# A change to a kernel

A Trainium2 kernel in raw Bass. Each change is traced through the code before it is run; then its result is given, and at the end why.

## The inputs

From the reference program:

~~~python
D_MODEL = 1024
BATCH = 1
SEQ = 256
DEPTH = 1
HEAD_DIM = 64
D_MIX = D_MODEL
GDN_HEADS = (D_MIX // 2) // HEAD_DIM
GDN_WIDTH = GDN_HEADS * HEAD_DIM
SWA_Q_HEADS = (D_MIX - GDN_WIDTH) // HEAD_DIM
SWA_KV_HEADS = 2
SWA_GROUP = SWA_Q_HEADS // SWA_KV_HEADS
SWA_WIDTH = SWA_Q_HEADS * HEAD_DIM
SWA_KV_WIDTH = SWA_KV_HEADS * HEAD_DIM
WINDOW = 128
CONV_WIDTH = 4
CHUNK = 64
D_FF = ((8 * D_MODEL // 3 + 255) // 256) * 256
PROJ_WIDTH = 4 * GDN_WIDTH + 2 * GDN_HEADS + SWA_WIDTH + 2 * SWA_KV_WIDTH
EPS = 1e-6
DEPTH_2 = 2
N_MIXERS = 2
N_HEADS = 16
HEAD_DIM_2 = D_MODEL // N_HEADS
CONV_WIDTH_2 = 3
BRANCHES = ((128, 1), (512, 4), (2048, 16))
NUM_BUCKETS = 32
MAX_DISTANCE = 2048
D_FF_2 = ((8 * D_MODEL // 3 + 255) // 256) * 256
NEG_INF = -1e30
_drawn_inputs = setup_inputs
def setup_inputs(seed=0):
    out = dict(first_inputs(seed))
    for name, value in second_inputs(seed + 1).items():
        if name != "x":
            out[name + "_2"] = value
    return out
def setup_inputs(seed=0):
    import zlib
    import numpy as np
    out = dict(_drawn_inputs(seed))
    spreads = {}
    factors = {'q_norm_w': 3.393, 'k_norm_w': 3.835, 'rel_bias_2': 3.025, 'sinks': 6.881}
    for name, (base, spread) in spreads.items():
        noise = np.random.default_rng([zlib.crc32(name.encode()), seed]).standard_normal(out[name].shape)
        drawn = base * np.exp(spread * noise) if base else spread * noise
        out[name] = __import__('jax').numpy.asarray(drawn.astype(out[name].dtype))
    for name, factor in factors.items():
        out[name] = (out[name] * factor).astype(out[name].dtype)
    return out
~~~

## The kernel

This version passes the check below. Parts that the changes do not touch are left out, as marked.

~~~python
from contextlib import ExitStack
import numpy as np
import concourse.bass as bass
from concourse import mybir
F32, F32R = mybir.dt.float32, mybir.dt.float32r
ALU, ACT, AX = mybir.AluOpType, mybir.ActivationFunctionType, mybir.AxisListType
P = 128
T = 256
TT = T // P
HALF = P // 2
D = 1024
KD = D // P
# ... lines 13 to 18 left out
RING = 3
# ... lines 20 to 24 left out
EARLY_BLOCKS = 1
W_IN, W_OUT = 0, 11
FFN_BASE = [15, 64, 113]
CONV_BASE, CONV_OUT = 48, 60
QKV_BASE, ATT_OUT = 97, 109
N_WEIGHTS = 146
MOD_START = (0, 8, 16, 20, 24)
MOD_COLS = (0, 2048, 4096, 5120)
MOD_TOTAL = MOD_START[-1]
LOOP_W = 14
MOD_AT = ((0, 8), (9, 1), (10, 1), (W_OUT, 1 + EARLY_BLOCKS), (W_OUT + 2, 2), (LOOP_W, 7 - EARLY_BLOCKS)) + tuple((FFN_BASE[0] + 3 * j + 2, 1) for j in (2, 3, 4, 5))
def raw_index(w):
    return w + sum(n for at, n in MOD_AT if at <= w)
STREAM_ORDER = [(raw_index(w), "w", w) for w in range(N_WEIGHTS)]
STREAM_ORDER += list(zip([r for r in range(N_WEIGHTS + MOD_TOTAL) if r not in {q for q, _, _ in STREAM_ORDER}],
                         ["mod"] * MOD_TOTAL, range(MOD_TOTAL)))
STREAM_ORDER.sort()
GATES_LAST = {6: 8, 7: 9, 8: 10, 9: 6, 10: 7}
ROW_OF = {(kind, n): r for r, kind, n in STREAM_ORDER}
LOADS = [(kind, n, ROW_OF[kind, GATES_LAST.get(n, n) if kind == "w" else n])
         for _, kind, n in STREAM_ORDER if kind == "w" or n >= MOD_START[1]]
LOAD_AT = {(kind, n): i for i, (kind, n, _) in enumerate(LOADS)}
# ... lines 47 to 50 left out
def gate_block(f, j):
    return FFN_BASE[f] + max(3 * j - 1, 0)
def down_block(f, j):
    return FFN_BASE[f] + 3 * j + (4 if j < JF - 1 else 2)
def steps_of_pe():
    at, n = {}, 0
    for w in range(FFN_BASE[0]):
        n += 1
        at[w] = n
# ... lines 60 to 79 left out
    at = {w: w % 3 for w in range(FFN_BASE[0])}
# ... lines 81 to 90 left out
CONSTS = dict(ident=P, headsel=2, ones=1, flip=P, tri=P, future=P, levels=(NEXP + 1) * P, alibi=384)
# ... lines 92 to 94 left out
    out, at = {}, 0
# ... lines 96 to 100 left out
N_FIRST = C_AT["ones"][1]
V_AT, N_VEC = columns(VECS)
BIG_LIST = [(n, "dve") for n in ("kb01", "kb23", "q01", "q23")] + [("eg", "act")] \
# ... lines 104 to 109 stand in the diff
    def __init__(self, new):
        self.x_lower_loaded = new("x_lower_loaded")
        self.x_upper_loaded = new("x_upper_loaded")
# ... lines 113 to 176 left out
        self.head_squared = new("head_squared")
        self.head_sums = new("head_sums")
        self.head_inv = new("head_inv")
        self.head_rms = new("head_rms")
        self.coef_ready = new("coef_ready")
        self.big_ready = new("big_ready")
        self.big_read_dve = new("big_read_dve")
        self.big_read_act = new("big_read_act")
# ... lines 185 to 188 left out
        self.xt_ready = new("xt_ready")
        self.x_copied = new("x_copied")
# ... lines 191 to 195 left out
        self.xtr_ready = new("xtr_ready")
        self.xc_ready = new("xc_ready")
        self.below_ready = new("below_ready")
# ... lines 199 to 223 left out
        self.v_ready = new("v_ready")
        self.scores_ready = new("scores_ready")
# ... lines 226 to 232 stand in the diff
        self.pv_hi = new("pv_hi")
        self.pv_lo = new("pv_lo")
# ... lines 235 to 247 left out
def build(nc, stream, x_in, consts_in, vectors_in, gab_in, t5_onehot, t5_log, rel_bias, out):
    t5_scratch = nc.dram_tensor("t5_scratch", (16, 384), F32, kind="Internal")
    with ExitStack() as ctx:
# ... lines 251 to 282 left out
        h_hi, h_lo = normed(0)
# ... lines 284 to 289 left out
        ident, tri, future, headsel, ones = (const(n) for n in ("ident", "tri", "future", "headsel", "ones"))
        level_mask = [consts[:, C_AT["levels"][0] + P * i:C_AT["levels"][0] + P * (i + 1)] for i in range(NEXP + 1)]
        with ExitStack() as one:
# ... lines 293 to 299 left out
            AT, X, qkT, XT = (p1(n, [P, 4, 4 * P]) for n in ("AT", "X_inv", "qkT", "XT"))
# ... lines 301 to 314 left out
            ss = p1("swa_stat", [P, 3, TT * 10])
# ... lines 316 to 318 left out
        sc1 = nt[:, 0:6, :].rearrange("p a b -> p (a b)").rearrange("p (h c) -> p h c", h=4)
# ... lines 320 to 340 left out
        sc_other = inv_b[:, 320:1856].rearrange("p (h c) -> p h c", h=4)
# ... lines 342 to 366 left out
        A = [acc[:, 512 * i:512 * (i + 1)] for i in range(4)]
        B = [ctx.enter_context(nc.psum_tensor(f"bank{i}", [P, 512], F32)) for i in range(4, 8)]
        STAT = B[2]
        mod_bank = [STAT, B[3], B[2], B[3]]
        conv_banks = [[b[:, :] for b in B[0:3]], A[0:3]]
# ... lines 372 to 378 stand in the diff
            v = block.rearrange("p (c two) -> p c two", two=2)
            return v[:, :, 0], v[:, :, 1]
# ... lines 381 to 388 left out
        def blocks_of(buf, p):
            return buf[:, 2 * p:2 * p + 2, :].rearrange("p g (i c) -> p (g i) c", c=P)
# ... lines 391 to 397 stand in the diff
        shift2 = mods[:, 24:32]
        gate1, gate2 = mods[:, 16:24], mods[:, 40:48]
# ... lines 400 to 422 left out
        def _(sp):
            def load(i):
                if i >= RING:
                    kind, n, _ = LOADS[i - RING]
# ... lines 427 to 457 left out
        def _(pool):
# ... lines 459 to 462 left out
            pool.tensor_copy(second_ident[:, :].rearrange("p (o n) -> p n o", o=2),
                             second_by_offset(ident.unsqueeze(1), 1)[:, 0]).then_inc(s.pool_zeroed, 1)
# ... lines 465 to 468 left out
            pool.wait_ge(s.head_rms, 1)
# ... lines 470 to 475 left out
            for gi in range(4):
                pool.wait_ge(s.big_read_dve, big_reads(BIG_INDEX[f"kk{gi}"], "dve"))
# ... lines 478 to 506 left out
        def _(act):
            steps = [0]
            def link(ins):
                steps[0] += 1
                ins.then_inc(s.act_step, 1)
                act.wait_ge(s.act_step, steps[0])
# ... lines 513 to 518 left out
            def hi(w):
                r = weight_load(w)
                act.wait_ge(raw_landed[r % RING], (r // RING + 1) * 16)
                if FORMER[w] is not None:
                    act.wait_ge(s.block_used, STEP[FORMER[w]])
                act.activation(high_of(w), raw_of(r), ACT.Copy).then_inc(s.hi_ready, 1)
# ... lines 525 to 532 left out
            def root(n):
                act.wait_ge(s.inv_ready, n + 1)
                act.activation(rms[:, :], inv[:, :], ACT.Sqrt).then_inc(s.rms_ready, 1)
                if n in (2, 4):
                    act.wait_ge(s.rstd_ready, ROWED.index(n) + 1)
                    act.activation(rrow[:, :], B[3][:, 256:512], ACT.Copy).then_inc(s.row_copied, 1)
            def h_high(n, ks=range(KD)):
                for k in ks:
# ... lines 541 to 543 left out
                    else:
                        act.activation(normed(n)[0][:, k, :], nt[:, k, :], ACT.Copy).then_inc(s.h_hi_ready, 1)
# ... lines 546 to 552 left out
            def mod_rows_copy(half, u):
                act.wait_ge(s.ada_used, 4 * half + 2 * u + 2)
                act.activation(mod_rows[half][u], B[u][:, :], ACT.Copy).then_inc(s.rows_copied, 1)
# ... lines 556 to 558 left out
            for q in range(4):
                act.activation(high_of(0)[:, 2 * q:2 * q + 2, :], raw_of(r)[:, 2 * q:2 * q + 2, :], ACT.Copy).then_inc(s.first_hi, 1)
# ... lines 561 to 566 left out
            act.activation(gab_wh[:, :], gab_w[:, :], ACT.Copy).then_inc(s.gab_hi, 1)
# ... lines 568 to 571 left out
            def feature(w):
                act.wait_ge(s.conv_done, w + 1)
                act.activation(dest[w], cacc.rearrange("p (a b) -> p a b", a=2), ACT.Silu).then_inc(s.feature_ready, 1)
                if w < 4:
                    act.wait_ge(s.feature_ready, w + 1)
                    act.activation(head_sq[w].rearrange("p (a b) -> p a b", a=2), dest[w], ACT.Square).then_inc(s.head_squared, 1)
            for w in range(6):
# ... lines 579 to 584 left out
                act.activation(pad[:, :, 3:259], A[w % 4].rearrange("p (a b) -> p a b", a=2), ACT.Copy).then_inc(s.pad_ready, 1)
                if w:
                    feature(w - 1)
                if w == 0:
                    act.wait_ge(s.gab_product, 1)
                    act.activation(gabT, B[0][0:16, 0:T], ACT.Copy).then_inc(s.gab_copied, 1)
# ... lines 591 to 598 left out
            def window_queries(w):
                act.wait_ge(s.block_used, w + 1)
                act.activation(qs[:, 2 * (w - 6):2 * (w - 6) + 2, :], two(A[w % 4]), ACT.Copy).then_inc(s.proj_evac, 1)
                act.activation(head_sq[w - 2], A[w % 4], ACT.Square).then_inc(s.head_squared, 1)
            def gates(w):
                act.wait_ge(s.block_used, w + 1)
                act.activation(zT[:, 2 * (w - 9):2 * (w - 9) + 2, :], two(A[w % 4]), ACT.Copy).then_inc(s.proj_evac, 1)
            hi(8)
            feature(5)
            window_queries(6)
            act.wait_ge(s.head_inv, 1)
            act.activation(hs[:, 2, :], hs[:, 1, :], ACT.Sqrt).then_inc(s.head_rms, 1)
            hi(9)
# ... lines 612 to 614 left out
            hi(10)
            act.wait_ge(s.block_used, 9)
            act.activation(ks[:, :], A[0][:, 0:256], ACT.Copy).then_inc(s.proj_evac, 1)
            act.activation(swa_vT, A[0][:, 256:512], ACT.Copy).then_inc(s.proj_evac, 1)
            act.activation(head_sq[6][:, 0:256], A[0][:, 0:256], ACT.Square).then_inc(s.head_squared, 1)
            act.wait_ge(s.big_ready, BIG_INDEX["eg"] + 1)
            act.activation(eg.rearrange("p a b -> p (a b)"), big("eg")[:, :], ACT.Exp).then_inc(s.big_read_act, 1)
# ... lines 622 to 635 stand in the diff
                for hh in hhs:
                    for part, (c0, c1) in enumerate(((0, 256), (256, 384))):
                        act.activation(sc[:, hh, c0:c1], sc[:, hh, c0:c1], ACT.Exp,
                                       bias=st[:, 1, 2 * hh + part:2 * hh + part + 1],
# ... lines 640 to 645 stand in the diff
                for hh in range(4):
                    act.wait_ge(s.ptrans_ready, 4 * a + hh + 1)
                    act.activation(pT[:, hh, :], bank[hh][:, 0:384], ACT.Copy).then_inc(s.ptrans_copied, 1)
            def pv_high(a, bank, dst):
                act.wait_ge(s.pv_ready, a + 1)
                act.activation(dst, bank.rearrange("p (a b) -> p a b", a=2), ACT.Copy).then_inc(s.pv_hi, 1)
            def compact_copy(l, p):
                act.wait_ge(s.xc_ready, 2 * (l - 1) + p + 1)
                act.activation(XC[:, p, :], B[2 + p][:, :], ACT.Copy).then_inc(s.xc_copied, 1)
            def below_copy(l, p):
                act.wait_ge(s.p_ready, 2 * (l - 1) + p + 1)
                act.activation(Pm[:, p, :], B[p][:, 0:256], ACT.Copy).then_inc(s.p_copied, 1)
            def corner_copy(p):
                act.wait_ge(s.p_ready, 2 * (NEXP - 1) + p + 1)
                act.activation(Pm6[p], B[p][HALF:P, :], ACT.Copy).then_inc(s.corner_copied, 1)
            def full_copy(n, gi, bank):
                act.wait_ge(s.xf_ready, n)
                act.activation(X[:, gi, :], bank[:, :], ACT.Copy).then_inc(s.xf_copied, 1)
            for gi in range(4):
                act.wait_ge(s.xtr_ready, gi + 1)
                act.activation(X[:, gi, :].rearrange("p (i lo hi) -> p i lo hi", lo=4, hi=32),
                               big(f"tr{gi}")[:, :].rearrange("p (i hi lo) -> p i lo hi", lo=4, hi=32), ACT.Copy).then_inc(s.x_copied, 1)
            for l in range(1, NEXP):
# ... lines 669 to 680 stand in the diff
            full_copy(2, 2, B[3])
            full_copy(3, 1, B[0])
            full_copy(4, 3, B[1])
            probs_copy(1, A, pT1)
            pv_high(1, A[0], h_hi[:, 6:8, :])
            act.wait_ge(s.u_ready, 1)
            act.activation(u0, B[0][:, :], ACT.Copy).then_inc(s.u_copied, 1)
            act.wait_ge(s.proj_evac, 6)
            act.activation(zT[:, :, :], zT[:, :, :], ACT.Silu).then_inc(s.gates_ready, 1)
            act.wait_ge(s.o0_ready, 1)
            for par in range(2):
                rows = slice(64 * par, 64 * par + 64)
                act.activation(oT[rows, :, 0:P], B[2 + par][rows, :].rearrange("p (a b) -> p a b", a=4), ACT.Copy).then_inc(s.o_copied, 1)
            act.wait_ge(s.vn_ready, 1)
            act.activation(vn, B[0][:, :], ACT.Copy).then_inc(s.vn_copied, 1)
            act.wait_ge(s.o1_ready, 1)
            for par in range(2):
                rows = slice(64 * par, 64 * par + 64)
                act.activation(oT[rows, :, P:T], B[par][rows, :].rearrange("p (a b) -> p a b", a=4), ACT.Copy).then_inc(s.o_copied, 1)
# ... lines 700 to 702 left out
            act.activation(os_[:, 2, :], os_[:, 1, :], ACT.Sqrt).then_inc(s.o_rms, 1)
            for i in range(2):
                act.wait_ge(s.o_gated, i + 1)
                act.activation(h_hi[:, 2 * i:2 * i + 2, :], oT[:, 2 * i:2 * i + 2, :], ACT.Copy).then_inc(s.o_hi_done, 1)
# ... lines 707 to 709 left out
            def silu(f, j, t):
# ... lines 711 to 713 left out
                act.activation(sg[:, T * t:T * t + T], B[t][:, 0:256], ACT.Silu,
                               scale=rms[:, t:t + 1] if f else 1.0).then_inc(s.silu_ready, 1)
            def hid_high(f, j):
                act.wait_ge(s.ht_ready, JF * f + j + 1)
                act.activation(hid_parts(j)[0].rearrange("p a b -> p (a b)"), B[2][:, :], ACT.Copy).then_inc(s.hid_hi_ready, 1)
            def spread(f, half):
                act.wait_ge(s.bc_ready, f + half + 1)
                act.activation(along[:, 512 * half:512 * half + 512], B[3][:, :], ACT.Copy).then_inc(s.bc_copied, 1)
# ... lines 722 to 727 left out
            def turn(n):
                link(act.activation(root_tmp[:, :], ones, ACT.Sqrt))
                for k in range(KD):
                    act.wait_ge(s.x_turned, 4 * (n - 2) + k // 2 + 1)
                    act.activation(normed(n)[0][:, k, :], turned(n, k), ACT.Identity, scale=norm_scale[n][:, k:k + 1]).then_inc(s.h_hi_ready, 1)
# ... lines 733 to 737 left out
            def ffn(f, following):
# ... lines 739 to 744 left out
                for j in range(JF):
# ... lines 746 to 748 left out
                    if f + j == 0:
                        act.wait_ge(s.h_lo_ready, 8 * 2)
                        for i, (c, t) in enumerate(BY_FEATURES):
                            act.wait_ge(s.xt_psum, i + 1)
                            act.activation(xt[:, t, 512 * c:512 * c + 512], A[2 * c + t], ACT.Copy).then_inc(s.xt_copied, 1)
# ... lines 754 to 771 left out
            for i in range(4):
# ... lines 773 to 779 left out
                act.activation(o_hi[:, 2 * i:2 * i + 2, :], yb, ACT.Copy).then_inc(s.by_hi, 1)
# ... lines 781 to 785 left out
            for i in range(5):
# ... lines 787 to 793 left out
                if i < 4:
# ... lines 795 to 797 left out
                    for t in range(TT):
                        act.activation(v2[:, i % 2, t, :], A[2][:, 256 * t:256 * t + 256], ACT.Copy, scale=rms[:, t:t + 1]).then_inc(s.v_scaled, 1)
# ... lines 800 to 807 left out
            for i, (c, t) in enumerate(BY_TOKENS):
                square_piece(6, i, c, t)
                if c:
                    act.wait_ge(s.fin_inv, t + 1)
                    act.activation(rms[:, t:t + 1], inv[:, t:t + 1], ACT.Sqrt).then_inc(s.fin_rms, 1)
            for i, (c, t) in enumerate(BY_TOKENS[0:3]):
                act.wait_ge(s.y_turned, i + 1)
                act.activation(stage[:, 4 * c:4 * c + 4, P * t:P * t + P], Bs[(2, 3, 0)[i]].rearrange("p (k c) -> p k c", k=4),
                               ACT.Copy).then_inc(s.staged_act, 1)
        @block.vector
        def _(dve):
            steps = [0]
            def link(ins):
                steps[0] += 1
                ins.then_inc(s.dve_step, 1)
                dve.wait_ge(s.dve_step, steps[0])
            def lo(w):
                dve.wait_ge(s.hi_ready, w)
                dve.tensor_tensor(low_of(w), raw_of(weight_load(w)), high_of(w), ALU.subtract).then_inc(s.lo_ready, 1)
            def accumulate(m):
                r = mod_load(m)
                part = max(i for i in range(4) if MOD_START[i] <= m)
                k = m - MOD_START[part]
                mod_acc = mod_accs[part]
                dve.wait_ge(raw_landed[r % RING], 16 * (r // RING + 1))
                if k:
                    dve.wait_ge(s.mod_accumulated, m - MOD_START[1])
                if part < 2:
                    new = mod_acc_first if k < FIRST_BLOCKS else mod_acc
                    old = mod_acc_first if k <= FIRST_BLOCKS else mod_acc
                    if k == 0:
                        dve.tensor_scalar(new, raw[:, r % RING, :], c_act[:, 0:1], None, ALU.mult).then_inc(s.mod_accumulated, 1)
                    else:
                        dve.scalar_tensor_tensor(out=new, in0=raw[:, r % RING, :], scalar=c_act[:, k:k + 1],
                                                 in1=old, op0=ALU.mult, op1=ALU.add).then_inc(s.mod_accumulated, 1)
                    return
                lower, upper = raw[:, r % RING, 0:BLOCK // 2], raw[:, r % RING, BLOCK // 2:]
                if k == 0:
                    link(dve.tensor_scalar(mod_acc, lower, c_act[:, 0:1], None, ALU.mult))
                else:
                    link(dve.scalar_tensor_tensor(out=mod_acc, in0=lower, scalar=c_act[:, 2 * k:2 * k + 1],
                                                  in1=mod_acc, op0=ALU.mult, op1=ALU.add))
                dve.scalar_tensor_tensor(out=mod_acc, in0=upper, scalar=c_act[:, 2 * k + 1:2 * k + 2],
                                         in1=mod_acc, op0=ALU.mult, op1=ALU.add).then_inc(s.mod_accumulated, 1)
            def modulation(part):
                dve.wait_ge(s.mod_summed, part)
# ... lines 854 to 862 left out
            def inverse_mean(n):
                dve.wait_ge(s.sumsq_ready, n + 1)
                link(dve.tensor_scalar(ms[:, :], B[3][:, 0:TT], 1.0 / D, EPS, ALU.mult, ALU.add))
                dve.reciprocal(inv[:, :], ms[:, :]).then_inc(s.inv_ready, 1)
# ... lines 867 to 869 left out
            def first_low(k):
                dve.wait_ge(s.h_hi_ready, k + 1)
                dve.tensor_tensor(h_lo[:, k, :], nt[:, k, :], h_hi[:, k, :], ALU.subtract).then_inc(s.h_lo_ready, 1)
# ... lines 873 to 915 left out
            def first_lows(quarters):
                r = weight_load(0)
                for q in quarters:
                    part = slice(2 * q, 2 * q + 2)
# ... lines 920 to 994 left out
            def big_read(name, ins):
                assert ("dve" == BIG_LIST[BIG_INDEX[name]][1])
                ins.then_inc(s.big_read_dve, 1)
            def wait_big(name):
                dve.wait_ge(s.big_ready, BIG_INDEX[name] + 1)
            def wait_read(name):
                dve.wait_ge(s.big_read_dve, big_reads(BIG_INDEX[name], "dve"))
# ... lines 1002 to 1009 left out
            dve.reciprocal(hs[:, 1, :], hs[:, 0, :]).then_inc(s.head_inv, 1)
            lo(9)
            hsv = hs[:, 2, :].rearrange("p (t c) -> p t c", t=TT)
            dve.wait_ge(s.head_rms, 1)
# ... lines 1014 to 1029 left out
            dve.wait_ge(s.big_read_act, big_reads(BIG_INDEX["eg"], "act"))
# ... lines 1031 to 1041 left out
            def decay(gi):
# ... lines 1043 to 1045 left out
                big_read(f"G{gi}", dve.tensor_tensor(four(DT[:, gi, :]), four(big(f"G{gi}")[:, :]),
# ... lines 1047 to 1053 left out
            for gi in range(4):
                wait_big(f"kk{gi}")
                dve.wait_ge(s.d_normed, gi + 1)
                big_read(f"kk{gi}", dve.tensor_tensor(AT[:, gi, :], big(f"kk{gi}")[:, :], DT[:, gi, :], ALU.mult))
            dve.wait_ge(s.head_sums, 2)
            link(dve.tensor_scalar(ss[:, 0, :], STAT[:, 96:116], 1.0 / HD, EPS, ALU.mult, ALU.add))
            dve.reciprocal(ss[:, 1, :], ss[:, 0, :]).then_inc(s.head_inv, 1)
# ... lines 1061 to 1070 stand in the diff
                                                    op0=ALU.mult, op1=ALU.mult))
            for i, name in enumerate(("sq01", "sq23")):
                wait_big(name)
                big_read(name, dve.scalar_tensor_tensor(out=qs[:, 2 * i:2 * i + 2, :], in0=qs[:, 2 * i:2 * i + 2, :],
                                                        scalar=qk_w[:, :], in1=two(big(name)), op0=ALU.mult, op1=ALU.mult))
            for gi in range(4):
# ... lines 1077 to 1082 stand in the diff
                    dve.wait_ge(s.scores_ready, 4 * a + hh + 1)
                    if a < 2:
                        head = 2 * a + hh // 2 + 4 * (hh % 2)
                        ins = dve.scalar_tensor_tensor(out=sc[:, hh, :], in0=const("alibi"), scalar=2.0 ** -(head + 1),
                                                       in1=bank[hh][:, 0:384], op0=ALU.mult, op1=ALU.add)
                    else:
                        ins = dve.tensor_tensor(sc[:, hh, :], t5[:, 4 * (a - 2) + hh, :], bank[hh][:, 0:384], ALU.add)
                    ins.then_inc(s.scores_biased, 1)
                    dve.wait_ge(s.scores_biased, 4 * a + hh + 1)
                    for part, (c0, c1) in enumerate(((0, 256), (256, 384))):
                        link(dve.tensor_reduce(st[:, 0, 2 * hh + part:2 * hh + part + 1], sc[:, hh, c0:c1], AX.X, ALU.max))
                c = slice(2 * hhs[0], 2 * hhs[-1] + 2)
                if a < 2:
                    sk = sink2[:, 4 * a + hhs[0]:4 * a + hhs[-1] + 1, :].rearrange("p h t -> p (h t)")
# ... lines 1097 to 1119 stand in the diff
                    dve.wait_ge(s.qt_ready, 2 * (l - 1) + p + 1)
                    for par, q in enumerate((B[p][:, 256:512], B[2 + p][:, 0:256])):
                        old, new = blocks_of_parity(now, p, par), blocks_of_parity(then, p, par)
                        if now is then:
                            dve.tensor_tensor(new[:, :, 0:HALF], old[:, :, 0:HALF], q.rearrange("p (q c) -> p q c", q=4),
                                              ALU.subtract).then_inc(s.x_updated, 1)
                        else:
# ... lines 1127 to 1142 stand in the diff
                    pv_low(0, A[0], h_lo[:, 4:6, :], h_hi[:, 4:6, :])
            for p in range(2):
                dve.wait_ge(s.qt_ready, 2 * (NEXP - 1) + p + 1)
                corner = X[0:HALF, 2 * p:2 * p + 2, :].rearrange("p g (i c) -> p (g i) c", c=P)[:, :, HALF:P]
                dve.tensor_tensor(corner, corner, B[2 + p][0:HALF, :].rearrange("p (q c) -> p q c", c=HALF),
                                  ALU.subtract).then_inc(s.xt_ready, 1)
            pv_low(1, A[0], h_lo[:, 6:8, :], h_hi[:, 6:8, :])
            lo(W_OUT + 2)
# ... lines 1151 to 1157 left out
            for _ in range(OUTPUT_BLOCKS):
                accumulate(at)
# ... lines 1160 to 1162 left out
            dve.reciprocal(os_[:, 1, :], os_[:, 0, :]).then_inc(s.o_inv, 1)
# ... lines 1164 to 1198 left out
            def turn(n, last):
# ... lines 1200 to 1214 left out
                dve.reciprocal(inv[:, :], ms[:, :]).then_inc(s.inv_ready, 1)
# ... lines 1216 to 1296 left out
            for i in range(5):
                w, a = QKV_BASE + 3 * i, i + 1
                if i:
                    softmax_max(a, Bs, sc2)
                if i < 4:
                    if i == 0:
                        lo(w + 2)
                        lo(w + 3)
                        dve.wait_ge(s.row_copied, 2)
                        link(dve.tensor_scalar(back(rrow2[:, :], TT), rrow[:, :].rearrange("p (n c) -> p n c", n=TT), HD ** -0.5, None, ALU.mult))
                    lo(w + 4)
                    dve.wait_ge(s.block_used, STEP[w])
                    for mt in range(2):
                        dve.tensor_tensor(q2[:, i % 2, mt, :].rearrange("p (n c) -> p n c", n=TT), back(A[0][:, T * mt:T * mt + T], TT),
# ... lines 1311 to 1316 stand in the diff
                    dve.tensor_tensor(k2[:, i % 2, :, :], two(A[1]), both(rrow[:, :]), ALU.mult).then_inc(s.qk_scaled, 1)
                    lo(w + 6)
                if i:
                    pv_low(a, A[3] if i < 4 else Bs[0], o_lo[:, 2 * i - 2:2 * i, :], o_hi[:, 2 * i - 2:2 * i, :])
            lo(FFN_BASE[2])
            lo(FFN_BASE[2] + 1)
            turn(5, ATT_OUT + 3)
            ffn(2, None)
            def final_stats(t):
# ... lines 1326 to 1328 left out
                dve.reciprocal(inv[:, t:t + 1], ms[:, t:t + 1]).then_inc(s.fin_inv, 1)
# ... lines 1330 to 1346 left out
        def _(pe):
# ... lines 1348 to 1489 left out
            def modulation(part, columns=range(16)):
                pe.wait_ge(s.mod_accumulated, MOD_START[part + 1] - MOD_START[1])
# ... lines 1492 to 1507 left out
            def project(w, halfway=None):
                wait_bank(w)
                if w < 2:
                    column_half(w, A[w], range(4, KD))
                else:
                    column_block(w, A[w % 4], halfway=halfway)
            for w in range(6):
                project(w)
                if w == 0:
                    pe.wait_ge(s.gab_lo, 1)
                    for k in range(KD):
                        a, b = gab_wh[:, 16 * k:16 * k + 16], gab_wl[:, 16 * k:16 * k + 16]
                        ins = three(B[0][0:16, 0:T], a, b, h_hi[:, k, :], h_lo[:, k, :], k == 0, k == KD - 1)
# ... lines 1521 to 1523 left out
                if w == 1:
                    pe.wait_ge(s.gab_copied, 1)
                    for t in range(TT):
                        ins = pe.transpose(STAT[:, 16 * t:16 * t + 16], gabT[:, P * t:P * t + P], ident[0:16, 0:16])
                    ins.then_inc(s.gab_ready, 1)
                if w == 4:
                    pe.wait_ge(s.masks_loaded, 16)
                    pe.wait_ge(s.gate_done, 1)
                    for t in range(TT):
# ... lines 1533 to 1542 stand in the diff
                before(name)
                for i, tile in enumerate(tiles):
                    for n, t in enumerate(tts):
                        for par in range(2):
                            col = coef(2 * tile + par, t)
                            ins = mm(big(name)[64 * par:64 * par + 64, width * i + P * n:width * i + P * n + P],
                                     col.broadcast_to([P, HD]), rhs, True, True)
                filled(name, ins)
            def by_token(name, src, t):
                before(name)
                for i in range(4):
                    ins = pe.transpose(big(name)[:, P * i:P * i + P], src[:, i, P * t:P * t + P], ident)
                filled(name, ins)
            def decay(gi):
                before(f"G{gi}")
                for i in range(4):
                    col = 8 * (gi // 2) + 2 * i + gi % 2
                    ins = mm(big(f"G{gi}")[:, P * i:P * i + P], g[:, col:col + 1].broadcast_to([P, P]), tri, True, True)
# ... lines 1561 to 1571 left out
            def kq_sums(w):
                pe.wait_ge(s.head_squared, w + 1)
                return head_sums(lambda i, t: head_sq[w][:, 256 * i + P * t:256 * i + P * t + P], 2, 64 + 4 * w, 16)
            def window_sums(w):
                pe.wait_ge(s.head_squared, w + 1)
# ... lines 1577 to 1602 left out
            project(9, lambda: decay(3))
# ... lines 1604 to 1607 left out
            for t in range(TT):
                ins = pe.transpose(A[3][:, P * t:P * t + P], swa_vT[:, P * t:P * t + P], ident)
# ... lines 1610 to 1621 stand in the diff
                        if a == 1:
                            pe.wait_ge(s.scores_biased, hh + 1)
                        elif a > 0:
                            pe.wait_ge(s.ptrans_copied, 4 * a - 4 + hh + 1)
                    for own in (True, False):
                        for hh in (2 * b, 2 * b + 1):
                            r = slice(64 * (hh % 2), 64 * (hh % 2) + 64)
                            if own:
                                mm(bank[hh][:, 0:256], q(b)[r, P:T], k(b)[r, 0:T], True, True)
                            else:
# ... lines 1632 to 1638 stand in the diff
                        pe.wait_ge(s.pv_lo, 1)
                    for i in range(3):
                        ins = pe.transpose(bank[hh][:, P * i:P * i + P], sc[:, hh, P * i:P * i + P], perm)
                    ins.then_inc(s.ptrans_ready, 1)
            def values(a, bank, pT, v, out=None):
# ... lines 1644 to 1648 left out
                for hh in range(4):
                    pe.wait_ge(s.ptrans_copied, 4 * a + hh + 1)
                    o = out[64 * (hh % 2):64 * (hh % 2) + 64, 256 * (hh // 2):256 * (hh // 2) + 256]
                    mm(o[:, 0:P], v(0, hh), pT[:, hh, 256:384], True, True)
                    mm(o[:, P:T], v(0, hh), pT[:, hh, 0:P], True, False)
                    ins = mm(o[:, P:T], v(1, hh), pT[:, hh, P:2 * P], False, True)
                ins.then_inc(s.pv_ready, 1)
            swa_q = lambda a: (lambda i: qs[:, 2 * a + i, :])
            swa_k = lambda i: ks[:, :]
            swa_v = lambda t, hh: vs[:, t, 64 * (hh % 2):64 * (hh % 2) + 64]
            pe.wait_ge(s.big_read_dve, big_reads(BIG_INDEX["sq23"], "dve"))
# ... lines 1660 to 1674 stand in the diff
                    ins = mm(B[2 + p][HALF * par:HALF * par + HALF, :].rearrange("p (q c) -> p q c", c=P),
                             second_ident[:, :], src, True, True)
                ins.then_inc(s.xc_ready, 1)
            def compact(l, p):
# ... lines 1679 to 1681 left out
                for q in range(4):
                    for par in range(2):
                        i = 2 * (q % 2) + par
                        ins = mm(B[2 + p][HALF * par:HALF * par + HALF, P * q:P * q + P],
                                 halves(X_of[l][:, 2 * p + q // 2, P * i:P * i + P], l)[1], ident, True, True)
# ... lines 1687 to 1726 left out
            for l in range(1, NEXP):
                for p in range(2):
                    if l > 1:
                        compact(l, p)
                    elif p:
                        pe.wait_ge(s.x_copied, 4)
                        chosen_rows(1)
# ... lines 1734 to 1745 stand in the diff
            turn_full(0, B[2])
            last_below(1)
# ... lines 1748 to 1752 left out
            transposes(1, A, sc_other, ident)
# ... lines 1754 to 1756 left out
            pe.wait_ge(s.xt_ready, 4 + 1)
# ... lines 1758 to 1771 left out
            pe.wait_ge(s.xt_ready, 4 + 2)
# ... lines 1773 to 1972 left out
def lay_out(v):
# ... lines 1974 to 2004 left out
    for _, kind, n in STREAM_ORDER:
# ... lines 2006 to 2008 left out
        part = max(i for i in range(4) if MOD_START[i] <= n)
        k, at = n - MOD_START[part], MOD_COLS[part]
# ... lines 2011 to 2051 left out
~~~

## The check

Each version is built for the chip and then run in the instruction-level simulator with its race detector on. The run must end, and the outputs must be finite and agree with the reference within bounds. A version can fail by a data race, a semaphore race, a deadlock, NaN or inf, wrong values, a read of memory that it has not written, or a refusal by the build. The simulator fills memory that was never written with NaN and refuses most reads of bytes that still belong to an earlier tile.

## Change 1, to the kernel above

~~~diff
--- before.py
+++ after.py
@@ -104,6 +104,7 @@
     + [(n, "dve") for n in ["v0", "v1", "kt"] + [f"{u}{gi}" for u in ("G", "kk", "qk") for gi in range(4)]
        + ["sk", "sq01", "sq23"]] + [(f"tr{gi}", "act") for gi in range(4)]
 BIG_INDEX = {n: i for i, (n, _) in enumerate(BIG_LIST)}
+BIG_BANKS = [0, 1, 2] * 2 + [0, 1] + [3, 2, 0, 1] * 3 + [3, 2, 0] + [1, 2, 0, 1]
 def big_reads(upto, engine):
     return sum(e == engine for _, e in BIG_LIST[:upto + 1])
 class Semaphores:
@@ -226,7 +227,9 @@
         self.scores_biased = new("scores_biased")
         self.negmax_ready = new("negmax_ready")
         self.exp_ready = new("exp_ready")
+        self.sums_inverted = new("sums_inverted")
         self.probs_ready = new("probs_ready")
+        self.probs_first_ready = new("probs_first_ready")
         self.ptrans_ready = new("ptrans_ready")
         self.ptrans_copied = new("ptrans_copied")
         self.pv_ready = new("pv_ready")
@@ -372,7 +375,7 @@
         Bs = [b[:, :] for b in B]
         acc_of = [None, A, Bs, A, A, A]
         turn_banks = {2: Bs[2:4] + A[0:2], 3: A, 4: Bs[2:4] + Bs[0:2], 5: Bs[2:4] + A[0:2]}
-        BIGB = [B[0], B[1], B[3]]
+        BIGB = [B[0], B[1], B[3], A[0]]
         def halves(block, l):
             if l % 2:
                 return block[:, 0:HALF], block[:, HALF:P]
@@ -391,7 +394,7 @@
         def blocks_of_parity(buf, p, par):
             return buf[:, 2 * p:2 * p + 2, :].rearrange("p g (i two c) -> p (g i) two c", two=2, c=P)[:, :, par, :]
         def big(name):
-            return BIGB[BIG_INDEX[name] % 3]
+            return BIGB[BIG_BANKS[BIG_INDEX[name]]]
         def soft_of(a):
             return soft_other if a == 1 else soft
         norm_scale = [a1[:, :], a2[:, :], vecs("mix0"), vecs("ffn0"), vecs("mix1"), vecs("ffn1"), vecs("final")]
@@ -622,14 +625,13 @@
             for gi in range(4):
                 act.wait_ge(s.d_shifted, gi + 1)
                 act.activation(DT[:, gi, :], DT[:, gi, :], ACT.Exp).then_inc(s.d_ready, 1)
+            act.wait_ge(s.head_inv, 2)
+            act.activation(ss[:, 2, :], ss[:, 1, :], ACT.Sqrt).then_inc(s.head_rms, 1)
             gates(9)
             hi(11)
-            act.wait_ge(s.head_inv, 2)
-            act.activation(ss[:, 2, :], ss[:, 1, :], ACT.Sqrt).then_inc(s.head_rms, 1)
             act.wait_ge(s.v_transposed, 1)
             act.activation(vs[:, :, :].rearrange("p t c -> p (t c)"), A[3][:, 0:T], ACT.Copy).then_inc(s.v_ready, 1)
             gates(10)
-            hi(12)
             def exps(a, sc, hhs=range(4)):
                 st = soft_of(a)
                 act.wait_ge(s.negmax_ready, 2 * a + hhs[0] // 2 + 1 if a < 2 else a + 3)
@@ -640,6 +642,12 @@
                                        accum_out=st[:, 2, 2 * hh + part:2 * hh + part + 1]).then_inc(s.exp_ready, 1)
                 if a < 2 and hhs[-1] == 3:
                     act.activation(st[:, 3, :], st[:, 3, :], ACT.Exp).then_inc(s.exp_ready, 1)
+            def divide_first_block(a, sc):
+                act.wait_ge(s.sums_inverted, a + 1)
+                st = soft_of(a)
+                for hh in range(4):
+                    act.activation(sc[:, hh, 256:384], sc[:, hh, 256:384], ACT.Copy,
+                                   scale=st[:, 5, 2 * hh + 1:2 * hh + 2]).then_inc(s.probs_first_ready, 1)
             def probs_copy(a, bank, pT):
                 if a == 0:
                     act.wait_ge(s.row_scaled, 2)
@@ -669,12 +677,21 @@
                 for p in range(2):
                     compact_copy(l, p)
                     below_copy(l, p)
-                if l < 5:
-                    exps((l - 1) // 2, (sc1, sc_other)[(l - 1) // 2], range(2 * ((l - 1) % 2), 2 * ((l - 1) % 2) + 2))
+                if l == 1:
+                    exps(0, sc1, range(2))
+                if l == 2:
+                    exps(0, sc1, range(2, 4))
+                if l == 3:
+                    exps(1, sc_other, range(2))
+                    hi(12)
+                if l == 4:
+                    divide_first_block(0, sc1)
+                    exps(1, sc_other, range(2, 4))
                 if l == 5:
                     probs_copy(0, A, pT1)
+                    divide_first_block(1, sc_other)
+                    pv_high(0, A[0], h_hi[:, 4:6, :])
                     hi(13)
-                    pv_high(0, A[0], h_hi[:, 4:6, :])
             corner_copy(0)
             full_copy(1, 0, B[2])
             corner_copy(1)
@@ -1061,10 +1078,6 @@
             for gi in range(4):
                 wait_big(f"qk{gi}")
                 big_read(f"qk{gi}", dve.tensor_tensor(qkT[:, gi, :], big(f"qk{gi}")[:, :], DT[:, gi, :], ALU.mult))
-            for _ in range(EARLY_BLOCKS):
-                accumulate(at)
-                at += 1
-            lo(W_OUT)
             wait_big("sk")
             dve.wait_ge(s.proj_evac, 3)
             big_read("sk", dve.scalar_tensor_tensor(out=ks[:, :], in0=ks[:, :], scalar=vecs("kn_w"), in1=big("sk")[:, 0:256],
@@ -1077,6 +1090,10 @@
                 dve.wait_ge(s.x_masked, gi + 1)
                 dve.tensor_tensor(four(XT[:, gi, :]), ident.unsqueeze(1).broadcast_to([P, 4, P]), four(XT[:, gi, :]),
                                   ALU.subtract).then_inc(s.xt_ready, 1)
+            for _ in range(EARLY_BLOCKS):
+                accumulate(at)
+                at += 1
+            lo(W_OUT)
             def softmax_max(a, bank, sc, hhs=range(4)):
                 st = soft_of(a)
                 for hh in hhs:
@@ -1097,23 +1114,26 @@
                     link(dve.tensor_tensor(st[:, 0, c], st[:, 0, c], sk, ALU.max))
                     link(dve.tensor_tensor(st[:, 3, c], sk, st[:, 0, c], ALU.subtract))
                 dve.tensor_scalar(st[:, 1, c], st[:, 0, c], -1.0, None, ALU.mult).then_inc(s.negmax_ready, 1)
-            def softmax_div(a, sc):
+            def softmax_inverse(a):
                 st = soft_of(a)
                 dve.wait_ge(s.exp_ready, 8 * (a + 1) + min(a + 1, 2))
                 if a < 2:
                     link(dve.tensor_tensor(st[:, 4, :], st[:, 2, :], st[:, 3, :], ALU.add))
-                    link(dve.reciprocal(st[:, 5, :], st[:, 4, :]))
+                    dve.reciprocal(st[:, 5, :], st[:, 4, :]).then_inc(s.sums_inverted, 1)
                 else:
-                    link(dve.reciprocal(st[:, 5, :], st[:, 2, :]))
+                    dve.reciprocal(st[:, 5, :], st[:, 2, :]).then_inc(s.sums_inverted, 1)
+            def softmax_div(a, sc):
+                st = soft_of(a)
+                dve.wait_ge(s.sums_inverted, a + 1)
                 for hh in range(4):
-                    for part, (c0, c1) in enumerate(((0, 256), (256, 384))):
-                        dve.tensor_scalar(sc[:, hh, c0:c1], sc[:, hh, c0:c1], st[:, 5, 2 * hh + part:2 * hh + part + 1],
-                                          None, ALU.mult).then_inc(s.probs_ready, 1)
+                    ins = dve.tensor_scalar(sc[:, hh, 0:256], sc[:, hh, 0:256], st[:, 5, 2 * hh:2 * hh + 1], None, ALU.mult)
+                    if a >= 2:
+                        ins = dve.tensor_scalar(sc[:, hh, 256:384], sc[:, hh, 256:384], st[:, 5, 2 * hh + 1:2 * hh + 2], None, ALU.mult)
+                    ins.then_inc(s.probs_ready, 1)
             def pv_low(a, bank, dst, high):
                 dve.wait_ge(s.pv_hi, a + 1)
                 dve.tensor_tensor(dst, bank.rearrange("p (a b) -> p a b", a=2), high, ALU.subtract).then_inc(s.pv_lo, 1)
             softmax_max(0, A, sc1, range(2))
-            softmax_max(0, A, sc1, range(2, 4))
             for l in range(1, NEXP):
                 now, then = X_of[l], X_of[l + 1]
                 for p in range(2):
@@ -1127,16 +1147,17 @@
                             dve.tensor_tensor(turned_to_next(new)[:, :, :, :, 0], turned_from(old, l)[:, :, :, :, 0],
                                               q.rearrange("p (q e high) -> p q high e", q=4, high=2), ALU.subtract).then_inc(s.x_updated, 1)
                 if l == 1:
+                    softmax_max(0, A, sc1, range(2, 4))
+                if l == 2:
                     softmax_max(1, A, sc_other, range(2))
-                if l == 2:
+                if l == 3:
                     softmax_max(1, A, sc_other, range(2, 4))
-                if l == 3:
+                    softmax_inverse(0)
+                if l == 4:
                     softmax_div(0, sc1)
-                if l == 4:
                     lo(W_OUT + 1)
-                    accumulate(at)
-                    at += 1
                 if l == 5:
+                    softmax_inverse(1)
                     softmax_div(1, sc_other)
                     accumulate(at)
                     at += 1
@@ -1311,6 +1332,7 @@
                                           rrow2[:, :].rearrange("p (n c) -> p n c", n=TT), ALU.mult).then_inc(s.qk_scaled, 1)
                     lo(w + 5)
                 if i:
+                    softmax_inverse(a)
                     softmax_div(a, sc2)
                 if i < 4:
                     dve.wait_ge(s.block_used, STEP[w + 1])
@@ -1533,10 +1555,17 @@
                         mm(STAT[:, 32 + 8 * t:40 + 8 * t], tri, g[:, 8 * t:8 * t + 8], True, True)
                     mm(STAT[:, 48:56], ones.broadcast_to([P, P]), g[:, 0:8], True, True).then_inc(s.cum_ready, 1)
             def before(name):
-                u = BIG_INDEX[name] - 3
-                if u >= 0:
-                    who = BIG_LIST[u][1]
-                    pe.wait_ge(s.big_read_dve if who == "dve" else s.big_read_act, big_reads(u, who))
+                at = BIG_INDEX[name]
+                former = [u for u in range(at) if BIG_BANKS[u] == BIG_BANKS[at]]
+                if not former and BIG_BANKS[at] == 3:
+                    pe.wait_ge(s.head_squared, 7)
+                if former:
+                    u = former[-1]
+                    name, who = BIG_LIST[u]
+                    if name.startswith("tr"):
+                        pe.wait_ge(s.x_copied, int(name[2:]) + 1)
+                    else:
+                        pe.wait_ge(s.big_read_dve if who == "dve" else s.big_read_act, big_reads(u, who))
             def filled(name, ins):
                 ins.then_inc(s.big_ready, 1)
             def rows(name, coef, tiles, rhs=ident, tts=range(TT), width=T):
@@ -1610,12 +1639,18 @@
             ins.then_inc(s.v_transposed, 1)
             for t in range(TT):
                 products("qk", qT, t)
-            project(10)
             pe.wait_ge(s.head_rms, 2)
             sat = lambda h, t: ss[:, 2, 10 * t + h:10 * t + h + 1]
             rows("sk", sat, (4,))
             rows("sq01", sat, (0, 1))
             rows("sq23", sat, (2, 3))
+            project(10)
+            for gi in range(4):
+                before(f"tr{gi}")
+                pe.wait_ge(s.xt_ready, gi + 1)
+                for i in range(4):
+                    ins = pe.transpose(big(f"tr{gi}")[:, P * i:P * i + P], XT[:, gi, P * i:P * i + P], ident)
+                ins.then_inc(s.xtr_ready, 1)
             def scores(a, bank, q, k):
                 for b in range(2):
                     for hh in (2 * b, 2 * b + 1):
@@ -1632,7 +1667,9 @@
                                 mm(bank[hh][:, 256:384], q(b)[r, 0:P], k(b)[r, 0:P], True, True).then_inc(s.scores_ready, 1)
             def transposes(a, bank, sc, perm):
                 for hh in range(4):
-                    pe.wait_ge(s.probs_ready, 8 * a + 2 * hh + 2)
+                    pe.wait_ge(s.probs_ready, 4 * a + hh + 1)
+                    if a < 2:
+                        pe.wait_ge(s.probs_first_ready, 4 * a + hh + 1)
                     if a == 0:
                         pe.wait_ge(s.scores_biased, 4 + hh + 1)
                     elif a == 1 and hh == 0:
@@ -1660,15 +1697,6 @@
             pe.wait_ge(s.v_ready, 1)
             pe.wait_ge(s.proj_evac, 6)
             scores(0, A, swa_q(0), swa_k)
-            for gi in range(4):
-                if gi < 3:
-                    before(f"tr{gi}")
-                else:
-                    pe.wait_ge(s.x_copied, 1)
-                pe.wait_ge(s.xt_ready, gi + 1)
-                for i in range(4):
-                    ins = pe.transpose(big(f"tr{gi}")[:, P * i:P * i + P], XT[:, gi, P * i:P * i + P], ident)
-                ins.then_inc(s.xtr_ready, 1)
             def chosen_rows(p):
                 for par in range(2):
                     src = XT[:, 2 * p:2 * p + 2, :].rearrange("p g (i two c) -> p (g i) two c", two=2, c=P)[:, :, par, :]
@@ -1734,12 +1762,12 @@
                     else:
                         pe.wait_ge(s.x_copied, 2)
                     below(l, p)
-                if l == 1:
-                    scores(1, A, swa_q(1), swa_k)
                 if l == 5:
                     transposes(0, A, sc1, ident)
                 for p in range(2):
                     change(l, p)
+                if l == 2:
+                    scores(1, A, swa_q(1), swa_k)
                 if l == 5:
                     values(0, A, pT1, swa_v)
             last_below(0)
~~~

### Trace

1. The hunks in order.
 - `BIG_BANKS` is a new table of PSUM banks, one per name in `BIG_LIST`.
 - Semaphores `sums_inverted` and `probs_first_ready` are new.
 - `BIGB` gains a fourth bank, `A[0]`, and `big()` indexes by the table.
 - ACT: the second `head_rms` root moves ahead of `gates(9)`, and `hi(12)` moves to l == 3. `divide_first_block` is new, the `exps` calls are rearranged, and `pv_high(0)` comes before `hi(13)`.
 - DVE: the `EARLY_BLOCKS` accumulate and `lo(W_OUT)` move behind the XT subtraction. Softmax splits into inverse and div, and three of the `softmax_max` calls move one level later. One `accumulate(at)` / `at += 1` pair goes from l == 4. A `softmax_inverse(a)` is added in the later attention loop.
 - PE: `before` is rewritten, `project(10)` moves behind `sq23`, and the `tr` transposes move ahead of `scores(0)`. `transposes` gets new counts, and `scores(1)` moves to l == 2.

2. Table length. `BIG_LIST` has indices 0-3 for kb/q, 4 eg, 5-7 v0, v1, kt, 8-11 G, 12-15 kk, 16-19 qk, 20-22 sk, sq01, sq23, and 23-26 tr. `BIG_BANKS` has 6 + 2 + 12 + 3 + 4 = 27 entries, which matches.

3. Bank reuse. G0 is the first user of bank 3 (`A[0]`) and waits `head_squared` 7. Increments: four features, two window queries, then the Square of `A[0][:, 0:256]`, the seventh. That Square follows both copies out of `A[0]` on ACT, whose queue is FIFO by the PSUM page of the Trainium skill. Could G0 be issued on PE before `project(8)`, for a cycle? In the former code kt (index 7) waited for the read of eg, which ACT does only after `block_used` 9. kt and then G0 therefore already stood after `project(8)`. No cycle.

4. Remaining reuse. kk0 waits G0, qk0 waits kk0, sk waits qk0, sq01 waits qk1, sq23 waits qk2, and tr0 waits qk3. tr1 waits sq01 and tr2 waits sq23. tr3 shares bank 1 with tr0 and takes `pe.wait_ge(s.x_copied, int(name[2:]) + 1)`, which is 1. The local rebinding of `name` comes after its use. `scores(0)` writes `A[0]` only after the `big_read_dve` wait for sq23, which covers sk. The banks close.

5. Does the moved root deadlock with PE? PE waits `head_rms` 2 before sk. ACT needs `head_inv` 2, which DVE gives after the kk reads and before the qk reads. Nothing there needs `project(10)`. ACT's `gates(9)` waits `block_used` 10, and `project(9)` precedes. `gates(10)` waits `block_used` 11, behind sq23, whose bank needs the qk2 read on DVE. DVE reaches that read without `lo(W_OUT)`. Closed.

6. tr before scores. `xt_ready` 1..4 comes from DVE after sq23 and the pool's mask. No step there needs scores, and the moved `accumulate` and `lo(W_OUT)` come after it. `lo(11)` waits `hi_ready` 11, which `hi(11)` after `gates(9)` supplies.

7. Softmax counts. DVE maximises heads 0-1 of a = 0 before the loop, heads 2-3 at l = 1, and a = 1 at l = 2 and 3, giving `negmax_ready` 1, 2, 3, 4. ACT `exps` at l = 1, 2, 3, 4 wait for 1, 2, 3, 4. `softmax_inverse(0)` at l = 3 waits `exp_ready` 9, reached at ACT's l = 2. `softmax_inverse(1)` at l = 5 waits 18, reached at ACT's l = 4. `divide_first_block(0)` at ACT's l = 4 waits `sums_inverted` 1, from DVE's l = 3. That wait also orders ACT's rewrite of columns 256:384 after its own exponentials. DVE divides only 0:256 for a < 2, so the writes are disjoint. `probs_ready` is 4 per a, and `transposes` waits `4 * a + hh + 1` plus `probs_first_ready`. Sound.

8. PE at l = 5. `transposes(0)` waits `probs_ready` 4 (DVE, l = 4) and `scores_biased` up to 8 (DVE, l = 3). `scores(1)` at l = 2 waits `scores_biased` up to 4, complete after DVE's l = 1. ACT's `divide_first_block(1)` waits `sums_inverted` 2, which needs DVE past the l = 5 updates. Those need `change(5, p)`, issued after `transposes(0)` and not dependent on that divide. No cycle.

9. Ring order. `MOD_AT` gives loads w10, m10, m11, w11, w12, m12, m13, w13, m14..m19, w14. Block w12 needs m10 freed, so `hi(12)` at l = 3 is supplied. `lo(12)` at DVE's l = 4 waits `hi_ready` 12. These close.

10. Count of accumulates. The streamed mod blocks are 8..23: 1 + 1 + 2 + 2 + 6 + 4 = 16. In the former loop l == 4 held `accumulate(at)` / `at += 1` and l == 5 held another, for the two blocks placed by `(W_OUT + 2, 2)`. After the change l == 4 holds only `softmax_div(0, sc1)` and `lo(W_OUT + 1)`, and l == 5 keeps its single accumulate. Is the removed one added elsewhere? The `EARLY_BLOCKS` loop is removed once and put back once, with `EARLY_BLOCKS = 1` and `MOD_AT` untouched. No other added line calls `accumulate`. `OUTPUT_BLOCKS` is defined in lines left out, but no hunk alters it.

11. Consequence. Each `accumulate` gives exactly one `mod_accumulated`. PE's `modulation(part)` waits `MOD_START[part + 1] - MOD_START[1]`: 8, 12 and 16 for parts 1, 2 and 3. The former code had to supply 16 for the last part and could supply no more, as only loads 8..23 exist. With one call gone the sum is 15, unless left-out callers make it up.

12. Two readings of the left-out callers. If they continue with `at`, m23 is never accumulated and `modulation(3)` waits for 16 for ever. If the feed-forward uses explicit numbers, `accumulate(21)` waits `mod_accumulated` 21 - 8 = 13 while only 12 can have been given (m8..m18 and m20), and DVE stops. The SP ring also stalls if its slot-free wait for the missing block stays unmet; its exact line is left out. DVE's own `dve.wait_ge(s.mod_summed, part)` then stands behind PE. Only a hidden loop that adapts its trip count could absorb the loss; the printed loop is `for _ in range(OUTPUT_BLOCKS)`.

13. Other places. In the later attention loop `softmax_inverse(a)` for a = 2..5 gives `sums_inverted` 3..6, each awaited as a + 1. The last tensor_scalar per head carries the increment for both, giving 4 per a and matching `transposes`.

14. Weighing. The bank table and the split softmax hold. The missing accumulate leaves a semaphore permanently one short on every schedule, and no printed access fails before it. The forecast is a hang, met in the modulation stages after the first mixer. The remaining doubt is the left-out accumulate callers.

Verdict before the run: it deadlocks (chance of passing: 8 in 100).

### Result

The version failed with a data race.

~~~text
PsumBankConflict: PSUM bank conflict (core 0): PE WRITE(bank4) and the earlier Activation READ(bank4) both use PSUM bank 4, partitions 0-31, and nothing orders them: the earlier instruction is Activation instruction #89 and engine PE is only synchronized with Activation instructions through #88.
Prior Instruction I-639 : ACT Activation wait:S[xtr_ready]>=3 out=[dt.float32@X_inv_set+1024:[[2048, 128], [1, 512]]] in=[dt.float32@bank4_set:[[512, 128], [128, 4], [1, 4], [4, 32]], 0, 1, 0] func=ActivationFunctionType.Copy  update:S[x_copied]++1
Current Instruction I-4279 :  PE Matmult wait:S[below_ready]>=1 out=[dt.float32@bank4_set:[[512, 64], [1, 64]]] in=[dt.float32@X_inv_set:[[2048, 128], [1, 64]], dt.float32@keys_queries_set+2048:[[3072, 128], [1, 64]]] start_tensor_calc=True stop_tensor_calc=True tile_size=(128, 64) tile_position=(0, 0) 
~~~

## Trying a fix

PE's matmul in `below(1, 0)` writes bank4, `B[0]`, while Activation #89, the `x_copied` copy that waits `xtr_ready` 3, may still read tr2 there. The old rule `% 3` put tr1 (24) in `B[0]`, so `pe.wait_ge(s.x_copied, 2)` covered its copy, #88. `BIG_BANKS` puts tr2 (25) there, which needs 3. Raising that wait keeps the new table; p = 1 already waits 4, which covers tr1 in `B[3]` before `chosen_rows(1)` and tr0 and tr3 in `B[1]`. A second fault, named by steps 10 to 12, is mended too: l == 4 lost one `accumulate`, leaving `mod_accumulated` at 15 of 16. It belongs behind `lo(W_OUT + 1)`, in ring order.

~~~diff
--- before.py
+++ after.py
@@ -1157,4 +1157,6 @@
                     softmax_div(0, sc1)
                     lo(W_OUT + 1)
+                    accumulate(at)
+                    at += 1
                 if l == 5:
                     softmax_inverse(1)
@@ -1761,5 +1763,5 @@
                         chosen_rows(1)
                     else:
-                        pe.wait_ge(s.x_copied, 2)
+                        pe.wait_ge(s.x_copied, 3)
                     below(l, p)
                 if l == 5:
~~~

The third copy needs only tr2, which PE has already issued, so waiting for 3 orders the bank write without a cycle. The restored call's block follows w12 in the ring, which `hi(12)` at l == 3 and `lo(W_OUT + 1)` free. The remaining risk is a fault later than the first race, in the split softmax or in left-out lines; the printed counts close, so passing is likely. Chance of passing: 82 in 100.

The patched version passed the check.

The run found no race and no hang (not run on a chip). The wait of 3 cures the race; `below(1, 0)` gives up its overlap with the tr2 copy. The `accumulate` hunk takes back part of the change, and no run tested it alone. "leaving `mod_accumulated` at 15 of 16" is a guess stated as fact: callers in left-out lines may make up the count. That `below` makes the reported write, and that the restored call takes the block after w12, also rest on left-out lines.

## Why change 1 failed

The rule comes from the message: two engines on one PSUM bank and the same partitions need an order. Before the change the count of 2 gave it, because the second copy was the one that emptied `B[0]`.

A chip could be harmed (not run). The Trainium skill's PSUM page says that two engines on one bank and quadrant at once raise `PSUM_COLLISION` and can corrupt data, and PE could also overwrite tr2 before ACT copies it.

The trace in hindsight. Step 4 went wrong. It followed each bank backwards to its previous user and ended "The banks close". Its only forward check was `scores(0)` on `A[0]`; it did not ask who writes `B[0]` after tr2. The printed wait next to `below(l, p)`, with `below_copy` reading `B[p][:, 0:256]`, pointed to that writer. Step 14's "The bank table and the split softmax hold", as to the bank table, and its "no printed access fails before it" inherit this, and the verdict therefore named a deadlock where the run reports a race.

Steps 10 to 12 counted one printed accumulate fewer with `MOD_AT` unchanged. The runs neither confirm nor refute a hang from it: the first stopped at the race, and the patched version had the call back. Whether left-out callers make up the count stays open, so step 14's "one short on every schedule" was firmer than step 12's doubt about a hidden loop allowed.

To carry over. When a change reassigns PSUM banks among tiles released by one counting semaphore, check forwards as well: for each bank's next user on another engine, inside or outside the table, confirm that its awaited count, or some other order, covers the last use of that bank.
